# A change to a kernel

A Trainium2 kernel in Tile. Each change is traced through the code before it is run; then its result is given, and at the end why.

## The inputs

From the reference program:

~~~python
D_MODEL = 1024
BATCH = 1
SEQ = 256
DEPTH = 2
GRID_W = 64
CTX_LEN = 256
D_MIX = D_MODEL
MIX_W = D_MIX // 4
EPS = 1e-6
GLA_HEADS = 4
GLA_DK = MIX_W // GLA_HEADS // 2
GLA_DV = MIX_W // GLA_HEADS
GLA_RANK = 16
GLA_GATE_NORM = 16.0
GLA_CHUNK = 16
RET_HEADS = 4
RET_DK = MIX_W // RET_HEADS
RET_DV = MIX_W // RET_HEADS
RET_CHUNK = 64
ROPE_BASE = 10000.0
S5_GROUP_CH = 16
S5_GROUPS = MIX_W // S5_GROUP_CH
S5_STATE = 64
DN_HEADS = 4
DN_DK = MIX_W // DN_HEADS
DN_DV = MIX_W // DN_HEADS
DN_CONV = 5
DN_CHUNK = 64
N_EXPERTS = 16
N_GROUPS = 4
EXPERTS_PER_GROUP = N_EXPERTS // N_GROUPS
TOP_K = 2
D_FF_EXPERT = D_MODEL // 2
N_MOD = 6
D_IN = sum(IN_SIZES)
F32 = jnp.float32
kernel_name = 'hybrid_dit_gla_ret_s5_gdn_moe'
~~~

The reference program's inputs, by name, type and shape:

~~~text
x: float32 [1, 256, 1024]
c: float32 [1, 1024]
ctx: float32 [1, 256, 1024]
c_ctx: float32 [1024]
w_ada: float32 [2, 1024, 6144]
b_ada: float32 [2, 6144]
norm_g: float32 [2, 2, 1024]
w_in: float32 [2, 1024, 3120]
w_out: float32 [2, 1024, 1024]
gla_gk_w: float32 [2, 2, 16, 128]
gla_gk_b: float32 [2, 2, 128]
ret_decay_logit: float32 [2, 2, 4]
s5_lambda_re: float32 [2, 2, 16, 64]
s5_lambda_im: float32 [2, 2, 16, 64]
s5_log_dt: float32 [2, 2, 16]
s5_b_re: float32 [2, 16, 64, 16]
s5_b_im: float32 [2, 16, 64, 16]
s5_c_re: float32 [2, 16, 16, 64]
s5_c_im: float32 [2, 16, 16, 64]
s5_d: float32 [2, 256]
s5_glu_w: float32 [2, 256, 256]
s5_glu_b: float32 [2, 256]
dn_conv_w: float32 [2, 5, 768]
dn_a_log: float32 [2, 2, 4]
dn_dt_bias: float32 [2, 2, 4]
router_w: float32 [1024, 16]
router_b: float32 [16]
moe_w_gate: float32 [2, 16, 1024, 512]
moe_w_up: float32 [2, 16, 1024, 512]
moe_w_down: float32 [2, 16, 512, 1024]
final_norm_g: float32 [1024]
~~~

## The kernel

This version passes the check below. Parts that the changes do not touch are left out, as marked.

~~~python
import numpy as np
import concourse.bass as bass
import concourse.tile as tile
from concourse import mybir
F32 = mybir.dt.float32
F32R = mybir.dt.float32r
BF16 = mybir.dt.bfloat16
I32 = mybir.dt.int32
AF = mybir.ActivationFunctionType
ALU = mybir.AluOpType
AX = mybir.AxisListType
PSUM = bass.MemoryType.PSUM
D = 1024
T = 512
LC = 256
EPS = 1e-6
FLOOR = -43.0
def shape_consts():
    c = {}
    p = np.arange(128)
    u, r = p[:, None], p[None, :]
    c["ident"] = (u == r).astype(np.float32)
# ... lines 23 to 67 left out
EARLY = ("ident", "eps", "ones", "pick")
class Consts:
    def __init__(self, nc, pool, src):
        self.nc, self.src, self.at = nc, src, {}
        blocks = self.blocks()
        widths = [sum(v.shape[1] for n, v in blocks.items() if (n in EARLY) == e) for e in (True, False)]
        self.t = [pool.tile([128, w], F32, name=f"consts{i}") for i, w in enumerate(widths)]
        at = [0, 0]
        for n, v in blocks.items():
            i = int(n not in EARLY)
            self.at[n] = (i, at[i], at[i] + v.shape[1])
            at[i] += v.shape[1]
    @staticmethod
    def blocks():
        b = shape_consts()
        return {n: b[n] for n in sorted(b, key=lambda n: n not in EARLY)}
    def load(self, i):
        a = self.t[0].shape[1]
        self.nc.sync.dma_start(self.t[i], self.src[:, a:] if i else self.src[:, :a])
    def __getitem__(self, k):
        i, a, b = self.at[k]
        return self.t[i][:, a:b]
    @staticmethod
    def array():
        return np.ascontiguousarray(np.concatenate(list(Consts.blocks().values()), axis=1).astype(np.float32))
class K:
    def __init__(self, tc, C, ps, u, sm, ring):
        self.tc, self.nc, self.C, self.ps, self.up, self.sm, self.rp = tc, tc.nc, C, ps, u, sm, ring
        self.eps = C["eps"]
        self.track = "a"
        self.cls, self.at, self.phase = 0, {}, 0
    def bank(self, name, track=None):
        t = track or self.track
        return self.ps.tile([128, 512], F32, name="ps_" + name, tag=t, bufs=BANKS[t])
    def u(self, name, n=1024, track=None):
        t = track or self.track
        return self.up.tile([128, 1024], F32, name=name, tag=t, bufs=TILES[t])[:, :n]
    def order(self, i):
        t = self.tc
        self.at[self.cls] = t.cur_priority
        self.cls = i = i + self.phase
        t.cur_priority = self.at.setdefault(i, int(100000 * i))
    def ring(self, name="ring", which=0):
        return self.rp.tile([128, 2048], F32, name=name, tag=f"ring{which}", bufs=RINGS[which])
    def parts(self, src, name, track="w"):
        n = int(np.prod(src.shape[1:]))
        out = []
        for x in ("hi", "lo"):
            t = self.u(f"{name}_{x}", n, track).bitcast(F32R)[:src.shape[0]]
            if len(src.shape) == 3:
                t = t.rearrange("p (a n) -> p a n", a=src.shape[1])
            out.append(t)
        self.nc.scalar.activation(out[0], src, AF.Copy)
        self.nc.vector.tensor_tensor(out[1], src, out[0].bitcast(F32), ALU.subtract)
        return out
    def exp_ln(self):
        self.tc.keep_in_program_order(self.nc.scalar.preload_act_table_set("natural_log_exp_and_others"))
    def s(self, name, shape, bufs=1):
        return self.sm.tile(shape, F32, name=name, tag=name, bufs=bufs)
def sigmoid(nc, t):
    nc.scalar.activation(t, t, AF.Ln, bias=1.0)
    nc.scalar.activation(t, t, AF.Exp, scale=-1.0)
def gla(k, qT, kT, v, zT, gkw, t0):
    nc, C = k.nc, k.C
    nt = 4 - t0
    q0 = t0 * 128
    NQ = nt * 128
    la = k.u("gla_la").rearrange("p (t n) -> p t n", t=4)
    for half in range(2):
        lo = k.bank("gla")
# ... lines 138 to 164 left out
    S = [{}, {}]
# ... lines 166 to 183 left out
    A = []
# ... lines 185 to 187 left out
    AD = k.u("gla_AD", 4 * nt * 32).rearrange("p (h t r) -> p h t r", h=4, t=nt)
    def level(lv, track=None):
# ... lines 190 to 220 left out
        xs = [level(lv) if lv > 1 else (qT, kT[:, q0:]) for lv in lvs]
# ... lines 222 to 289 left out
def ret(k, qT, kT, v, dlog, t0):
    nc, C = k.nc, k.C
    nt = 4 - t0
    NQ = nt * 128
# ... lines 294 to 319 left out
        pv = p.rearrange("p (a n) -> p a n", a=2)
        xs = x[:, :, o:o + 256]
# ... lines 322 to 327 left out
    for half in range(2):
# ... lines 329 to 335 left out
    S = [{}, {}]
# ... lines 337 to 357 left out
    A = []
# ... lines 359 to 396 left out
def tri_inverse(nc, N, G, X, P):
    def view(t, row, col, n, nr, ncol, step):
        return bass.AP(tensor=t.tensor, offset=t.offset + col * 32 + row,
                       ap=[list(t.ap[0]), [step, n], [32, ncol], [1, nr]])
    nc.vector.tensor_scalar(view(G, 1, 0, 16, 1, 1, 66), view(N, 1, 0, 16, 1, 1, 66), -1.0, None, op0=ALU.mult)
    for b in (2, 4, 8):
        nb = 16 // b
        step = 2 * b * 33
        C, A = view(N, b, 0, nb, b, b, step), view(G, 0, 0, nb, b, b, step)
        B, O = view(G, b, b, nb, b, b, step), view(G, b, 0, nb, b, b, step)
# ... lines 407 to 416 left out
    def dot(eng, out, left, right, nr, ncol, nk, scratch):
        pv = scratch[:, :ncol * nr * nk].rearrange("p (c r k) -> p c r k", c=ncol, r=nr)
        eng.tensor_tensor(pv, left.rearrange("p k r -> p r k")[:, None].to_broadcast([128, ncol, nr, nk]),
                          right[:, :, None].to_broadcast([128, ncol, nr, nk]), ALU.mult)
        if eng is nc.vector:
            eng.tensor_reduce(out, pv, op=ALU.add, axis=AX.X)
        else:
            while nk > 2:
                nk //= 2
                eng.tensor_tensor(pv[:, :, :, :nk], pv[:, :, :, :nk], pv[:, :, :, nk:2 * nk], ALU.add)
            eng.tensor_tensor(out, pv[:, :, :, 0], pv[:, :, :, 1], ALU.add)
# ... lines 428 to 434 left out
def dn(k, dram, xs, cw, gab, prm, t0):
    nc, C = k.nc, k.C
    nt = 4 - t0
    NQ = nt * 128
# ... lines 439 to 474 left out
    def in_rows(y):
        r = k.u("dn_rows")
        for half in range(2):
            p = k.bank("dn")
            for t in range(2):
                for hp in range(2):
                    tt = 2 * half + t
                    o = (2 * t + hp) * 128
                    nc.tensor.transpose(p[:, o:o + 128], y[:, hp, tt * 128:(tt + 1) * 128], C["ident"])
            nc.scalar.activation(r[:, half * 512:half * 512 + 512], p, AF.Copy)
        return r.rearrange("p (t h n) -> p t h n", t=4, h=4)
# ... lines 486 to 509 left out
    pv = p[:, :128].rearrange("p (a t n) -> p a t n", a=4, t=4)
# ... lines 511 to 519 left out
    nb, later, first = t1[:, :, :8], t1[:, :, 8:12], t1[:, :, 12:]
# ... lines 521 to 535 left out
    be = k.s("dn_be", [128, 4, 8])
# ... lines 537 to 550 left out
        pv = p.rearrange("p (q r) -> p q r", q=16)
# ... lines 552 to 579 left out
    ktb, xl = xx[:, :512], xx[:, 512:].rearrange("p (t h r) -> p t h r", t=4, h=4)
# ... lines 581 to 602 left out
        k.track = "a"
    k.order(k.tune["inv"])
    N, G = k.u("dn_N"), k.u("dn_G")
# ... lines 606 to 608 left out
    X = k.u("dn_X")
    X, gb = X[:, :512], X[:, 512:]
    P = [p[:, i:i + 1024] for p in (k.ring("dn_P", 1), k.ring("dn_P", 1)) for i in (0, 1024)]
# ... lines 612 to 621 left out
        k.track = "a"
# ... lines 623 to 643 left out
    xl = xl.rearrange("p t h r -> p (t h) r")
    xe, gq = (x.rearrange("p (q r) -> p q r", q=16) for x in (xx[:, :512], gb))
# ... lines 646 to 651 left out
    pv, xv = (x.rearrange("p (t h) r -> p t h r", t=4) for x in (p, xe))
# ... lines 653 to 669 left out
    for d in range(2):
        f = slice(4 * d, 4 * d + 4)
        VB = vr if d else k.u("dn_VB").rearrange("p (t h n) -> p t h n", t=4, h=4)
        KO.append(kr if d else KO0)
        for out, src, fac, eng in ((KE, kr, eg[:, 0], nc.vector), (VB, vr, be, nc.gpsimd), (KO[d], kr, eg[:, 1], nc.gpsimd)):
# ... lines 675 to 685 left out
        for half in range(2):
# ... lines 687 to 754 left out
    for n in range(8):
        for d in range(2):
# ... lines 757 to 759 left out
            S = sbd[d][n % 2]
# ... lines 761 to 803 left out
def cmul(nc, eng, o, a, b, tmp, neg_im=False):
    eng.tensor_tensor(o[0], a[0], b[0], ALU.mult)
    eng.tensor_tensor(tmp, a[1], b[1], ALU.mult)
    eng.tensor_tensor(o[0], o[0], tmp, ALU.subtract)
    eng.tensor_tensor(o[1], a[0], b[1], ALU.mult)
    eng.tensor_tensor(tmp, a[1], b[0], ALU.mult)
    if neg_im:
        nc.vector.scalar_tensor_tensor(o[1], o[1], -1.0, tmp, op0=ALU.mult, op1=ALU.subtract)
    else:
        eng.tensor_tensor(o[1], o[1], tmp, ALU.add)
def s5_steps(k, lam):
# ... lines 815 to 817 left out
    def w(i):
        return sm[:, i]
    TWO_PI = 6.283185307179586
# ... lines 821 to 858 left out
    for _ in range(3):
# ... lines 860 to 867 left out
def s5(k, dram, dramk, st, get, bc, dskip, gw, gb, t0):
# ... lines 869 to 874 left out
    k.track = "b"
# ... lines 876 to 882 left out
        hi = [pw[:, i, n:n + 1].to_broadcast([128, n, 16]) for i in range(2)]
# ... lines 884 to 887 left out
        pv = pw[:, i].rearrange("p n g -> p g n")
# ... lines 889 to 899 left out
    def spread(eng, name, h, src, a0, pp, neg):
        gs = slice(8 * h, 8 * h + 8)
        o = [k.u(name).rearrange("p (g t c) -> p g t c", g=8, t=8) for _ in range(2)]
        tm = k.u("s5_tm").rearrange("p (g t c) -> p g t c", g=8, t=8)
        cmul(nc, eng, o, [src[:, a0 + i, gs, None].to_broadcast([128, 8, 8, 16]) for i in range(2)],
             [pp[:, i, gs, :, None].to_broadcast([128, 8, 8, 16]) for i in range(2)], tm, neg_im=neg)
        return o
    def matrices(h):
        F = spread(e, "s5_F", h, bbv, 0, pin, False)
# ... lines 909 to 918 left out
        E = spread(v, "s5_E", h, bcv, 2, pout, True)
# ... lines 920 to 945 left out
    W = [k.u("s5_W").rearrange("p (g n) -> p g n", g=16) for _ in range(2)]
    R = k.u("s5_R")
# ... lines 948 to 954 left out
    for n in (1, 2, 4, 8, 16, 32):
        m = min(n, 63 - n)
        cmul(nc, e, [W[i][:, :, n + 1:n + 1 + m] for i in range(2)], [W[i][:, :, 1:m + 1] for i in range(2)],
             [W[i][:, :, n:n + 1].to_broadcast([128, 16, m]) for i in range(2)], tw[:, :, :m])
    yield
    k.track = "b"
# ... lines 961 to 969 left out
    for h in range(2):
        inj, E, Tm = M0 if h == 0 else matrices(1)
        hs = slice(8 * h, 8 * h + 8)
        I = k.u("s5_I").rearrange("p (a g n) -> p a g n", a=2, g=8)
# ... lines 974 to 987 left out
        v.tensor_tensor(I[:, 0], I[:, 0], t[:, 0], ALU.add)
        v.tensor_tensor(I[:, 1], I[:, 1], t[:, 1], ALU.subtract)
        for i in range(2):
            v.tensor_tensor_scan(t[:, i].rearrange("p g n -> p (g n)"), R[:, 512 * h:512 * h + 512],
# ... lines 992 to 995 left out
        e.tensor_tensor(t[:, 1], w[0], t[:, 1], ALU.mult)
        for i, op in ((0, ALU.subtract), (1, ALU.add)):
            v.tensor_tensor(w[i][f, :, 1:], t[f, i, :, :63], I[f, i, :, :63], op)
            x, y1, z1 = (a.rearrange("p g (e n) -> p g e n", e=2) for a in (w[i][b], t[b, i], I[b, i]))
# ... lines 1000 to 1006 left out
        pv = p[:, :8 * nch].rearrange("p (g n) -> p g n", g=8)
# ... lines 1008 to 1025 left out
    k.track = "b"
# ... lines 1027 to 1040 left out
        v.tensor_scalar(x, p[:, :n], gb[:, o:o + 1], FLOOR, op0=ALU.add, op1=ALU.max)
        nc.scalar.activation(x, x, AF.Exp, scale=-1.0)
        sigmoid(nc, x)
        v.tensor_tensor(out[:, o].rearrange("p (n s) -> p s n", s=8), yt[:, o], x.rearrange("p (s n) -> p s n", s=8),
                        ALU.mult)
    yield out
SECTIONS = dict(gq=(0, 128), gk=(128, 256), gv=(256, 512), gg=(512, 768), gz=(768, 800), rq=(800, 1056), rk=(1056, 1312),
                rv=(1312, 1568), rg=(1568, 1824), su=(1824, 2080), dq=(2080, 2336), dk=(2336, 2592), dv=(2592, 2848),
                dg=(2848, 3104), ab=(3104, 3120))
LOADS = (("dk",), ("gz", "ab"), ("dv",), ("dq",), ("gv",), ("gq", "gk"), ("su",), ("rk",), ("rq",), ("rv",), ("gg",), ("dg",),
         ("rg",))
BIG, CAP_BIG, CAP = 6, 128, 64
PARTS = ((3, 6, 3), (8, 0, 0))
VIA = 15
ROWS = CAP * VIA + (CAP_BIG - CAP) * BIG
GROUPS = [(0,)] + [(BIG + 2 * i, i + 1, BIG + 2 * i + 1) for i in range(BIG - 1)]
KEPT = ("gz", "gv", "gqk", "rk", "rv", "rq", "gg", "dg", "rg")
def width(load):
    return sum(SECTIONS[n][1] - SECTIONS[n][0] for n in load)
def small_params(a):
    def per_part(x):
        x = np.asarray(x)
        return np.moveaxis(x.reshape(-1, 128), 1, 0)
    def everywhere(x):
        x = np.asarray(x).reshape(1, -1)
        return np.broadcast_to(x, (128, x.size))
# ... lines 1067 to 1077 left out
    lam = [np.asarray(a[n]).transpose(1, 3, 0, 2) for n in ("s5_lambda_re", "s5_lambda_im")]
    lam.append(np.repeat(np.asarray(a["s5_log_dt"]).transpose(1, 0, 2)[:, None], 64, 1))
    blocks["lam"] = np.stack(lam, 2).reshape(128, 96)
    for i in range(2):
# ... lines 1082 to 1098 left out
def arrays(a):
# ... lines 1100 to 1105 left out
    w = a["w_in"].reshape(2, 8, 128, 3120)
    for j, load in enumerate(LOADS):
        cols = np.concatenate([w[..., SECTIONS[n][0]:SECTIONS[n][1]] for n in load], -1)
        out[f"w_in{j}"] = cols.transpose(0, 2, 1, 3).reshape(2, 128, -1)
# ... lines 1110 to 1112 left out
    d = a["moe_w_down"].reshape(32, 4, 128, 2, 512).transpose(0, 3, 2, 1, 4).reshape(32, 2, 128, 2048)
    out["w_moe"] = np.concatenate([g, u, d], 1)
    gk = np.zeros((2, 33, 256), np.float32)
    gk[:, :16, :128] = a["gla_gk_w"][:, 0]
# ... lines 1117 to 1120 left out
    for n in ("s5_b_re", "s5_b_im"):
        bc.append(np.tile(a[n].transpose(0, 2, 1, 3).reshape(2, 64, 256), (1, 2, 1)))
    for n in ("s5_c_re", "s5_c_im"):
        bc.append(np.tile(a[n].transpose(0, 3, 1, 2).reshape(2, 64, 256), (1, 2, 1)))
# ... lines 1125 to 1127 left out
def mods(k, P, sc, w, mod, layer, part):
# ... lines 1129 to 1139 left out
    nc.vector.tensor_tensor(mod[:, 4 * part:4 * part + 4], q[:, :8].rearrange("p (a b) -> p a b", b=2),
                            P["b_ada"][:, o:o + 4][:, :, None].to_broadcast([128, 4, 2]), ALU.add)
def rstd(k, xT, lo, hi):
    nc, C = k.nc, k.C
    n = hi - lo
    p = k.bank("rstd")
    for r in range(4):
        sq = k.u("sq", 2 * n).rearrange("p (a n) -> p a n", a=2)
        nc.scalar.activation(sq, xT.t[r].rearrange("p (a n) -> p a n", a=2)[:, :, lo:hi], AF.Square)
        for e in range(2):
            j = 2 * (r % 2) + e
# ... lines 1151 to 1160 left out
    def __init__(self, k, name, n, track="w", dt=F32):
        self.n, self.per = n, 1024 // n
        self.t = [k.u(name, track=track).bitcast(dt) for _ in range(8 // self.per)]
    def __call__(self, i, a=0, b=None):
        o = (i % self.per) * self.n
        return self.t[i // self.per][:, o + a:o + (self.n if b is None else b)]
def modulate(k, xT, g, mod, shift, lo, parts):
    nc = k.nc
    n = T - lo
    A = k.s("mod_A", [128, 8, 2], bufs=2)
# ... lines 1171 to 1191 left out
def product3(nc, p, x, w, i, n, step=512):
    m = p.shape[-1]
    for a, b in ((0, 0), (0, 1), (1, 0)):
        for o in range(0, m, step):
            c = slice(o, min(o + step, m))
            nc.tensor.matmul(p[:, c], x[a], w[b][:, c], start=i + a + b + o == 0, stop=i == n - 1 and a == 1,
                             skip_group_check=True)
def project(k, hT, w, load, t0, take, ready=()):
    nc = k.nc
    name = load[0]
    ready = list(ready)
    def parts(src):
        if ready:
            return ready.pop(0)
        k.order(k.tune["split"])
        q = k.parts(src, "wi")
        k.order(k.tune["proj"])
        return q
    def done(*a):
        k.order(k.tune["take"])
        take(*a)
        k.order(k.tune["proj"])
    if name in ("gv", "rv"):
        ws = []
# ... lines 1216 to 1243 left out
def mixers(k, I, P, S, modulated, load_w, between, layer):
    nc, C = k.nc, k.C
    t0 = 2 * layer
    NQ = T - t0 * 128
# ... lines 1248 to 1283 left out
    def proj(name, w=None, ready=()):
        j = [name in load for load in LOADS].index(True)
        project(k, hT, load_w(j) if w is None else w, LOADS[j], t0, take, ready)
    def kept(name, n=1024):
        t = k.u("k_" + name, n)
        nc.sync.dma_start(t, keep[name][:, :n])
        return t
    def two(t):
        return t.rearrange("p (a n) -> p a n", a=2)
    def four(t):
        return t.rearrange("p (t n) -> p t n", t=4)
    def s5_in():
        return got["su"].rearrange("p (h s n) -> p h s n", h=2, s=8)
    def glu_w():
        gw = k.u("glu_w", 512)
        nc.sync.dma_start(gw, I["glu_w"][layer])
        return gw.rearrange("p (h n) -> p h n", h=2)
# ... lines 1301 to 1306 left out
    k.track = "b"
# ... lines 1308 to 1323 left out
        k.track = "a"
        next(m_dn)
        k.track = "b"
# ... lines 1327 to 1340 left out
    k.track = "a"
# ... lines 1342 to 1347 left out
    k.track = "b"
# ... lines 1349 to 1356 left out
    k.track = "a"
    o_dn = norm_gate(k, o_d, two(kept("dg", 2 * NQ)))
    k.order(u["gla"])
    k.track = "b"
    o_gla = norm_gate(k, o, two(kept("gg", 2 * NQ)))
    k.order(u["ret"])
    k.track = "a"
# ... lines 1364 to 1366 left out
    return [o_gla, o_ret, o_s5, o_dn]
def out_project(k, ws, mix, xT, mod, t0):
    nc = k.nc
    q0 = t0 * 128
# ... lines 1371 to 1390 left out
def route(k, h2, P, nt, by_load):
# ... lines 1392 to 1394 left out
    x, sel, ms, oh1, oh2, rank, t = (buf[:, i * 64:i * 64 + nt * 16].rearrange("p (t e) -> p t e", t=nt)
                                     for i in range(7))
# ... lines 1397 to 1400 left out
    pv = p[:, :nt * 16].rearrange("p (t e) -> p t e", t=nt)
# ... lines 1402 to 1410 left out
    v.tensor_scalar(x, pv, FLOOR, None, op0=ALU.max)
# ... lines 1412 to 1423 left out
    def first_max(o, src, w):
        n = src.shape[-1]
        mb = m[:, :, None].to_broadcast([128, nt, n])
        v.tensor_reduce(m, src, op=ALU.max, axis=AX.X)
        v.tensor_tensor(o, src, mb, ALU.is_equal)
        v.tensor_tensor(o, o, w[:, None].to_broadcast([128, nt, n]), ALU.mult)
        v.tensor_reduce(m, o, op=ALU.max, axis=AX.X)
        v.tensor_tensor(o, o, mb, ALU.is_equal)
# ... lines 1432 to 1439 left out
    pv = k.bank("route")[:, :(nt + 1) * 16].rearrange("p (t e) -> p t e", e=16)
# ... lines 1441 to 1446 left out
    mxi = k.sm.tile([128, 1], I32, name="rt_mxi", tag="rt_mxi")
# ... lines 1448 to 1463 left out
    big = k.u("rt_big").rearrange("p (t a e) -> p t a e", t=4, a=16)
    sq = big[:, 0]
    l = k.u("rt_l")
    key, place, base, slots, last = (l[:, i * 16:i * 16 + 16] for i in range(5))
# ... lines 1468 to 1475 left out
    order = k.sm.tile([128, 16], I32, name="rt_order", tag="rt_order")
# ... lines 1477 to 1479 left out
    v.tensor_reduce(rby, big, op=ALU.add, axis=AX.X)
    v.tensor_scalar(base, place, float(BIG), float(CAP_BIG - CAP), op0=ALU.min, op1=ALU.mult)
    v.scalar_tensor_tensor(base, place, float(CAP), base, op0=ALU.mult, op1=ALU.add)
    v.tensor_scalar(slots, place, float(BIG), float(CAP_BIG - CAP), op0=ALU.is_lt, op1=ALU.mult)
    v.tensor_scalar(slots, slots, float(CAP), None, op0=ALU.add)
    v.tensor_tensor(key, cnt, slots, ALU.subtract)
    v.tensor_reduce(mx, key, op=ALU.max, axis=AX.X)
    v.tensor_scalar(mx, mx, 0.0, None, op0=ALU.max)
# ... lines 1488 to 1490 left out
    v.tensor_tensor(t, cw, ok, ALU.mult)
    v.tensor_tensor(cwo, cw, t, ALU.subtract)
    v.scalar_tensor_tensor(rank, pv[:, :nt], -1.0, base[:, None].to_broadcast([128, nt, 16]), op0=ALU.add, op1=ALU.add)
    v.tensor_scalar(rank, rank, float(ROWS - 1), None, op0=ALU.min)
    v.tensor_scalar(last, place, float(VIA), None, op0=ALU.is_lt)
    v.tensor_tensor(ok, ok, last[:, None].to_broadcast([128, nt, 16]), ALU.mult)
# ... lines 1497 to 1500 left out
    wm = k.s("rt_wm", [128, 2, 4])[:, :, :nt]
    for i, oh in enumerate((oh1, oh2)):
        for o, src in ((r, rank), (wm, ok)):
            v.tensor_tensor(t, oh, src, ALU.mult)
            v.tensor_reduce(o[:, i], t, op=ALU.add, axis=AX.X)
    v.tensor_tensor(wm, wm, s, ALU.mult)
    slot = k.sm.tile([128, 2, 4], I32, name="rt_slot", tag="rt_slot")
    v.tensor_copy(slot[:, :, :nt], r)
    return rsel, cwo, mxi, cw, rby, order, slot, wm, wl
def token_rows(k, h2, nt):
    nc, C = k.nc, k.C
    hi, lo = [], []
    for t in range(nt):
        a, b = k.u("h2_hi", track="a"), k.u("h2_lo", track="a")
        hi.append(a.bitcast(F32R))
        lo.append(b.bitcast(F32R))
        for half in range(2):
            p = k.bank("moe", "a")
            for i in range(4):
                nc.tensor.transpose(p[:, i * 128:(i + 1) * 128], h2(4 * half + i, t * 128, (t + 1) * 128), C["ident"])
            c = slice(512 * half, 512 * half + 512)
            nc.scalar.activation(hi[t][:, c], p, AF.Copy)
            nc.vector.tensor_tensor(lo[t][:, c], p, a[:, c], ALU.subtract)
    return hi, lo
def overflow(k, I, h2, xT, mod, cwo, mxi, nt, layer):
    nc, C = k.nc, k.C
    q0 = T - nt * 128
    def add(acc, t):
        c = q0 + t * 128
        s = 1 if c < LC else 0
        for half in range(2):
            p = k.bank("moe")
            for i in range(4):
                o = 512 * half + 128 * i
                nc.tensor.transpose(p[:, i * 128:(i + 1) * 128], acc[:, o:o + 128], C["ident"])
            for i in range(4):
                m = 4 * half + i
                x = xT(m, c, c + 128)
                nc.vector.scalar_tensor_tensor(x, p[:, i * 128:(i + 1) * 128], mod[:, 40 + m, s:s + 1], x, op0=ALU.mult,
                                               op1=ALU.add)
    n = nc.values_load(mxi[:1], min_val=0, max_val=T)
    with k.tc.If(n > 0):
        NT = nt * 128
        acc = [k.u("ov_acc") for _ in range(nt)]
        wt = [k.u("ov_w", track="w") for _ in range(2)]
        for a in acc:
            nc.gpsimd.memset(a, 0.0)
        with k.tc.For_i(0, 16, 1) as e:
            def chunk(i):
                return I["w_moe"][bass.ds(e + 16 * layer, 1), i].rearrange("a p (j n) -> p (a j) n", j=4)
            act = []
            for f in range(4):
                ps = []
                for i in (0, 2):
                    w = wt[i // 2].rearrange("p (j n) -> p j n", j=8)
                    for h in range(2):
                        nc.sync.dma_start(w[:, 4 * h:4 * h + 4], chunk(i + h)[:, :, f * 128:f * 128 + 128])
                    ps.append(k.bank("moe")[:, :NT])
                    for j in range(8):
                        nc.tensor.matmul(ps[-1], w[:, j], h2(j), start=j == 0, stop=j == 7)
                if f % 2 == 0:
                    act.append(k.u("ov_act"))
                a = act[-1][:, (f % 2) * NT:(f % 2 + 1) * NT]
                nc.scalar.activation(a, ps[0], AF.Silu)
                nc.vector.tensor_tensor(a, a, ps[1], ALU.mult)
            for half in range(2):
                c = slice(512 * half, 512 * half + 512)
                for h in range(2):
                    w = wt[h].rearrange("p (j n) -> p j n", j=2)
                    nc.sync.dma_start(w, chunk(4 + half)[:, 2 * h:2 * h + 2])
                    for t in range(nt):
                        p = k.bank("moe")
                        for f in range(2):
                            o = f * NT + t * 128
                            nc.tensor.matmul(p, act[h][:, o:o + 128], w[:, f], start=f == 0, stop=f == 1)
                        nc.vector.scalar_tensor_tensor(acc[t][:, c], p, cwo[:, t, 0:1], acc[t][:, c], op0=ALU.mult,
                                                       op1=ALU.add)
            tmp = k.u("ov_tmp", 64).rearrange("p (t e) -> p t e", t=4)[:, :nt]
            nc.vector.tensor_copy(tmp[:, :, :15], cwo[:, :, 1:])
            nc.vector.tensor_copy(cwo[:, :, :15], tmp[:, :, :15])
        for t in range(nt):
            add(acc[t], t)
class Experts:
    def __init__(self, k, acts):
        self.k, self.nc, self.acts = k, k.nc, acts
    def weights(self, e, i, src):
        k, nc = self.k, self.nc
        if e % 2 == 0:
            w = k.ring("w_moe", i % 2)
            nc.sync.dma_start(w, src)
            return lambda b: w[:, 512 * b:512 * b + 512]
        ws = [k.u("w_moe", track="w") for _ in range(2)]
        for h, w in enumerate(ws):
            nc.sync.dma_start(w, src[:, 1024 * h:1024 * h + 1024])
        return lambda b: ws[b // 2][:, b % 2 * 512:b % 2 * 512 + 512]
    def gather(self, sel, n, hi, lo):
        k, nc = self.k, self.nc
        nt = len(hi)
        xs = [k.u("xe", 4 * n, track="b") for _ in range(2)]
        for m in range(0, 8, 2):
            p = k.bank("gather", self.acts[0])[:, :2 * n]
            for i in range(2):
                ms = slice((m + i) * 128, (m + i + 1) * 128)
                for j, rows in enumerate(hi + lo):
                    nc.tensor.matmul(p[:, i * n:(i + 1) * n], rows[:, ms], sel[j % nt], start=j == 0, stop=j == 2 * nt - 1)
            x = xs[m // 4][:, m % 4 * n:(m % 4 + 2) * n]
            if m % 4:
                nc.scalar.activation(x, p, AF.Copy)
            else:
                nc.vector.tensor_copy(x, p)
        return lambda i, a, b: xs[i // 4][:, i % 4 * n + a:i % 4 * n + b]
    def inward(self, x, cap, weight):
        k, nc = self.k, self.nc
        if cap == 64:
            p = k.bank("up", "p")
            out = [p[:, :256], p[:, 256:]]
        else:
            out = [k.bank("up", "p") for _ in range(2)]
        for j in range(2):
            for half in range(2):
                w = weight(2 * j + half)
                for i in range(4):
                    kw = dict(start=half + i == 0, stop=half * 4 + i == 7, skip_group_check=True)
                    if cap == 64:
                        for c in range(2):
                            nc.tensor.matmul(out[j][64 * c:64 * c + 64], x(4 * half + i),
                                             w(i)[:, 256 * c:256 * c + 256], **kw)
                    else:
                        nc.tensor.matmul(out[j], x(4 * half + i), w(i), **kw)
        return out
    def between(self, pg, pu, cap):
        k, nc, C = self.k, self.nc, self.k.C
        n = 4 * cap
        act = k.u("act", n)
        nc.scalar.activation(act, pg, AF.Silu)
        nc.vector.tensor_tensor(act, act, pu, ALU.mult)
        p = k.bank("actT", self.acts[1])
        for f in range(n // 128):
            nc.tensor.transpose(p[:, f * 128:(f + 1) * 128], act[:, f * 128:(f + 1) * 128], C["ident"])
        aT = k.u("actT", n)
        nc.scalar.activation(aT, p[:, :n], AF.Copy)
        if cap == 64:
            return [aT[:, f * 128 + 64 * c:f * 128 + 64 * c + 64] for c in range(2) for f in range(2)]
        return [aT[:, f * 128:f * 128 + 128] for f in range(4)]
    def outward(self, aT, cap, ds):
        k, nc = self.k, self.nc
        y = k.u("y", 8 * cap)
        if cap == 64:
            p = k.bank("down", self.acts[2])
            for i in range(4):
                for half in range(2):
                    nc.tensor.matmul(p[64 * half:64 * half + 64], aT[i], ds[half](i), start=i == 0, stop=i == 3)
            nc.vector.tensor_copy(y, p)
        else:
            for half in range(2):
                p = k.bank("down", self.acts[2])
                for i in range(4):
                    nc.tensor.matmul(p, aT[i], ds[half](i), start=i == 0, stop=i == 3)
                o = y[:, 512 * half:512 * half + 512]
                if half:
                    nc.vector.tensor_copy(o, p)
                else:
                    nc.scalar.activation(o, p, AF.Copy)
        return y
    def back(self, sel, w):
        k, nc, C = self.k, self.nc, self.k.C
        nt = sel.shape[1]
        s = k.u("back", nt * 128).rearrange("p (t a s) -> p t a s", t=nt, a=2)
        nc.vector.tensor_tensor(s, sel.bitcast(F32)[:, :, None].to_broadcast([128, nt, 2, 64]),
                                w[:, :, None, None].to_broadcast([128, nt, 2, 64]), ALU.mult)
        p = k.bank("back", self.acts[1])
        for t in range(nt):
            nc.tensor.transpose(p[:, t * 128:(t + 1) * 128], s[:, t].rearrange("p a s -> p (a s)"), C["ident"])
        b = k.u("backT", nt * 128)
        nc.vector.tensor_copy(b, p[:, :nt * 128])
        return b
def selection(k, sel, ranks, cap):
    s = [128] + list(sel.shape[1:])
    k.nc.vector.tensor_tensor(sel, k.C["row_f"][:, None, None, :cap].to_broadcast(s), ranks[:, :, :, None].to_broadcast(s),
                              ALU.is_equal)
def moe(k, I, P, S, h2, xT, mod, between):
    nc, C = k.nc, k.C
    nt = 4
    k.track = "b"
    rsel, cwo, mxi, cw, rby, order, slot, wm, wl = route(k, h2, P, nt, True)
    hi, lo = token_rows(k, h2, nt)
    X = Experts(k, "aba")
    def gather(group):
        n = sum(CAP_BIG if r < BIG else CAP for r in group)
        sel = k.u("sel", nt * n).bitcast(F32R).rearrange("p (t s) -> p t s", t=nt)
        at, o = {}, 0
        for r in sorted(group):
            c = CAP_BIG if r < BIG else CAP
            at[r] = (o, o + c)
            o += c
        bigs, small = [r for r in group if r < BIG], sorted(r for r in group if r >= BIG)
        for r in bigs:
            selection(k, sel[:, :, None, slice(*at[r])], (rby if r else rsel)[:, :, r:r + 1], CAP_BIG)
        if small:
            o = at[small[0]][0]
            selection(k, sel[:, :, o:].rearrange("p t (g s) -> p t g s", s=CAP), rby[:, :, small[0]:small[-1] + 1], CAP)
        x = X.gather([sel[:, t] for t in range(nt)], n, hi, lo)
        return [(r, at[r][1] - at[r][0], lambda i, a=at[r]: x(i, *a), sel[:, :, slice(*at[r])]) for r in group]
    first = [X.weights(0, i, I["w_moe"][0, i]) for i in range(6)]
    todo = gather(GROUPS[0])
    overflow(k, I, h2, xT, mod, cwo, mxi, nt, 0)
    _, at = nc.values_load_multi_w_load_instructions(order[:1, 1:], engines=(mybir.EngineType.SP,), min_val=0, max_val=15)
    turn = [r for group in GROUPS for r in group]
    def weight(r, i):
        if not r:
            return first[i]
        return X.weights(turn.index(r), i, I["w_moe"][bass.ds(at[r - 1], 1), i].rearrange("a p n -> p (a n)"))
    groups = list(GROUPS[1:])
    before = []
    pu = X.inward(todo[0][2], todo[0][1], lambda i: weight(todo[0][0], i))
    for e in range(16):
        r, cap, _, sel = todo.pop(0)
        aT = X.between(*pu, cap)
        if len(todo) < 2 and groups:
            todo += gather(groups.pop(0))
        ds = [weight(r, 4 + half) for half in range(2)]
        if todo:
            pu = X.inward(todo[0][2], todo[0][1], lambda i: weight(todo[0][0], i))
        y = X.outward(aT, cap, ds)
        if e == 15:
            back = X.back(sel, wl)
            k.exp_ln()
            k.order(7)
            between(PARTS[0][2], True)
            k.order(6)
            break
        o = CAP * r + (CAP_BIG - CAP) * min(r, BIG)
        if cap == CAP:
            for half in range(2):
                nc.scalar.dma_start(S["Y"][o:o + cap, 512 * half:512 * half + 512], y[64 * half:64 * half + 64])
        else:
            nc.scalar.dma_start(S["Y"][o:o + cap], y)
        if e == 14:
            for t in range(nt):
                ya, yb = k.u("ya", track="a"), k.u("yb", track="a")
                for i, o in ((0, ya), (1, yb)):
                    nc.gpsimd.indirect_dma_start(out=o, out_offset=None, in_=S["Y"],
                                                 in_offset=bass.IndirectOffsetOnAxis(ap=slot[:, i, t:t + 1], axis=0))
                nc.scalar.activation(ya, ya, AF.Copy, scale=wm[:, 0, t:t + 1])
                nc.vector.scalar_tensor_tensor(ya, yb, wm[:, 1, t:t + 1], ya, op0=ALU.mult, op1=ALU.add)
                before.append(ya)
    ps = [k.bank("last", "aaaabbpp"[m]) for m in range(8)]
    for m in range(4):
        for half in range(2):
            hs = slice(64 * half, 64 * half + 64)
            nc.tensor.matmul(ps[4 * half + m], y[hs, m * 128:(m + 1) * 128], back[hs], start=True, stop=False,
                             skip_group_check=True)
    for t in range(nt):
        for m, p in enumerate(ps):
            nc.tensor.matmul(p[:, t * 128:(t + 1) * 128], before[t][:, m * 128:(m + 1) * 128], C["ident"], start=False,
                             stop=True, skip_group_check=True)
    for s in (1, 0):
        a, b = (0, LC) if s else (LC, T)
        for m, p in enumerate(ps):
            x = xT(m, a, b)
            nc.vector.scalar_tensor_tensor(x, p[:, a:b], mod[:, 40 + m, s:s + 1], x, op0=ALU.mult, op1=ALU.add)
def moe_last(k, I, P, h2, xT, mod):
    nc = k.nc
    nt, NT = 2, 256
    q0 = T - NT
    k.track = "b"
    rsel, cwo, mxi, cw = route(k, h2, P, nt, False)
    hi, lo = token_rows(k, h2, nt)
    X = Experts(k, "bbb")
    def gather(e):
        sel = k.u("sel", nt * 4 * CAP).bitcast(F32R).rearrange("p (t g s) -> p t g s", t=nt, g=4)
        selection(k, sel, rsel[:, :, e:e + 4], CAP)
        x = X.gather([sel[:, t].rearrange("p g s -> p (g s)") for t in range(nt)], 4 * CAP, hi, lo)
        return [(lambda i, a=g * CAP: x(i, a, a + CAP), sel[:, :, g]) for g in range(4)]
    todo = gather(0)
    first = [[X.weights(e, i, I["w_moe"][16 + e, i]) for i in range(n)] for e, n in ((0, 6), (1, 4))]
    overflow(k, I, h2, xT, mod, cwo, mxi, nt, 1)
    ps = [k.bank("last", "a") for _ in range(4)]
    ps = [ps[m // 2][:, m % 2 * NT:(m % 2 + 1) * NT] for m in range(8)]
    def weight(e, i):
        return first[e][i] if e < 2 and i < len(first[e]) else X.weights(e, i, I["w_moe"][16 + e, i])
    pu = X.inward(todo[0][0], CAP, lambda i: weight(0, i))
    for e in range(16):
        _, sel = todo.pop(0)
        aT = X.between(*pu, CAP)
        b = X.back(sel, cw[:, :, e])
        if len(todo) == 2 and e < 12:
            todo += gather(e + 3)
        ds = [weight(e, 4 + half) for half in range(2)]
        if todo:
            pu = X.inward(todo[0][0], CAP, lambda i: weight(e + 1, i))
        y = X.outward(aT, CAP, ds)
        for m in range(4):
            for half in range(2):
                hs = slice(64 * half, 64 * half + 64)
                nc.tensor.matmul(ps[4 * half + m], y[hs, m * 128:(m + 1) * 128], b[hs], start=e + m % 2 == 0, stop=e == 15,
                                 skip_group_check=True)
    k.exp_ln()
    for m, p in enumerate(ps):
        x = xT(m, q0, T)
        nc.vector.scalar_tensor_tensor(x, p, mod[:, 40 + m, 0:1], x, op0=ALU.mult, op1=ALU.add)
def trunk(tc, I, out):
    nc = tc.nc
    from contextlib import ExitStack
    with ExitStack() as st:
        pool = lambda n, b, **kw: st.enter_context(tc.tile_pool(name=n, bufs=b, **kw))
        pp, ring, u, sm = pool("pp", 1), pool("ring", 1), pool("u", 1), pool("sm", 1)
        ps, dr = pool("ps", 1, space=PSUM), pool("dr", 1, space=bass.MemoryType.DRAM)
        nc.scalar.preload_act_table_set("natural_log_exp_and_others")
        shapes = {n: x.shape[1] for n, x in small_params(None).items()}
        P, o = {}, 0
        pt = pp.tile([128, sum(shapes.values())], F32, name="params")
# ... lines 1813 to 1816 left out
        C = Consts(nc, pp, I["consts"])
        C.load(0)
        k = K(tc, C, ps, u, sm, ring)
        def load(src, n=2048, which=0, queue=nc.sync):
            w = k.ring(which=which)
            queue.dma_start(w[:, :n], src)
            return w
        def rows(src):
            x = Rows(k, "xT", T, "b")
            for i, t in enumerate(x.t):
                nc.sync.dma_start(t, src[:, 1024 * i:1024 * i + 1024])
            return x
        xT = rows(I["xT"])
        mod = [pp.tile([128, 48, 2], F32, name=f"mod{i}") for i in range(2)]
        S = dict(dram=[dr.tile([128, 1024], F32, name=f"scratch{i}") for i in range(4)],
                 dram5=[dr.tile([16, 8, 240], F32, name=f"scratch5{i}") for i in range(2)],
                 xT=dr.tile([128, 4096], F32, name="xT_kept"),
                 keep=[{n: dr.tile([128, 1024], F32, name=f"keep_{n}{i}") for n in KEPT} for i in range(2)],
                 Y=dr.tile([ROWS, 1024], F32, name="Y"))
        S["s5"] = s5_steps(k, P["lam"].rearrange("p (a g) -> p a g", a=3))
        sc = pp.tile([128, 8, 32], F32, name="sc")
# ... lines 1838 to 1843 left out
        nc.vector.tensor_tensor(sc[:, :, :2], cv.rearrange("p (i s) -> p i s", s=2), cs.rearrange("p (i s) -> p i s", s=2),
                                ALU.mult)
        assert 4 + sum(map(sum, PARTS)) == 24
        todo = [(i, j) for i in range(2) for j in range(12)]
        def condition(first=False, both=False):
            i, j = todo.pop(0)
            src = [I["w_ada"][12 * i + j, h] for h in range(2)]
            if first and j == 3:
                w = [[k.u("w_ada", track="w") for _ in range(2)] for _ in src]
                for ts, x in zip(w, src):
                    for a, t in enumerate(ts):
                        nc.sync.dma_start(t, x[:, 1024 * a:1024 * a + 1024])
                w = [[t[:, o:o + 512] for t in ts for o in (0, 512)] for ts in w]
            else:
                w = [load(x, which=h * (first or both)) for h, x in enumerate(src)]
                w = [[t[:, 512 * i:512 * i + 512] for i in range(4)] for t in w]
            mods(k, P, sc, w, mod[i], i, j)
        for _ in range(4):
            condition(True)
        for layer in range(2):
# ... lines 1864 to 1866 left out
            def load_w(j):
                late = layer and LOADS[j][0] in ("dk", "gz", "dv", "dq")
                n = 8 * width(LOADS[j])
                return load(I[f"w_in{j}"][layer], n, queue=nc.gpsimd if late else nc.sync)[:, :n].rearrange("p (i n) -> p i n", i=8)
            def between(n, both=False):
                for _ in range(n):
                    condition(both=both)
            def modulated():
                k.track = "a"
                return modulate(k, xT, g[:, layer, 0], mod[layer], 0, 0, True)
            if layer:
                for i, t in enumerate(xT.t):
                    nc.sync.dma_start(S["xT"][:, 1024 * i:1024 * i + 1024], t)
            mix = mixers(k, I, P, S, modulated, load_w, between, layer)
            ws = [load(I["w_out"][4 * layer + i], which=i % 2).rearrange("p (i n) -> p i n", i=8) for i in range(4)]
            xT = rows(S["xT"] if layer else I["xT"])
            out_project(k, ws, mix, xT, mod[layer], t0)
# ... lines 1884 to 1892 left out
        k.track = "b"
# ... lines 1894 to 1900 left out
TUNE = (
# ... lines 1902 to 1906 left out
TILES = dict(a=9, b=12, w=12)
BANKS = dict(a=4, b=2, p=2)
RINGS = (3, 3)
def build(nc, shapes):
    I = {n: nc.dram_tensor("in_" + n, list(s), F32, kind="ExternalInput").ap() for n, s in shapes.items()}
    out = nc.dram_tensor("out", [128, 2048], F32, kind="ExternalOutput").ap()
    with tile.TileContext(nc, schedule_with_timeline_sim=True) as tc:
        trunk(tc, I, out)
def kernel(**inputs):
    import concourse.bacc as bacc
    from concourse.bass_utils import run_bass_kernel_spmd
    arr = arrays(inputs)
    nc = bacc.Bacc("TRN2", target_bir_lowering=False, num_devices=1)
    build(nc, {n: x.shape for n, x in arr.items()})
    r = run_bass_kernel_spmd(nc, [{"in_" + n: x for n, x in arr.items()}], core_ids=[0])
    o = r.results[0]["out"]
    return np.ascontiguousarray(o.reshape(128, 8, 256).transpose(2, 1, 0).reshape(1, 256, 1024))
~~~

## The check

Each version is built for the chip and then run in the instruction-level simulator with its race detector on. The run must end, and the outputs must be finite and agree with the reference within bounds. A version can fail by a data race, a semaphore race, a deadlock, NaN or inf, wrong values, a read of memory that it has not written, or a refusal by the build. The simulator fills memory that was never written with NaN and refuses most reads of bytes that still belong to an earlier tile. Tile gives a tile its slot at its first write; tiles of one tag take their slots in the order in which the code first writes them, while other ready work may be reordered; a deadlock over slots is found when the kernel is built.

## Change 1, to the kernel above

~~~diff
--- before.py
+++ after.py
@@ -1050,7 +1050,7 @@
 LOADS = (("dk",), ("gz", "ab"), ("dv",), ("dq",), ("gv",), ("gq", "gk"), ("su",), ("rk",), ("rq",), ("rv",), ("gg",), ("dg",),
          ("rg",))
 BIG, CAP_BIG, CAP = 6, 128, 64
-PARTS = ((3, 6, 3), (8, 0, 0))
+PARTS = ((6, 6, 0), (8, 0, 0))
 VIA = 15
 ROWS = CAP * VIA + (CAP_BIG - CAP) * BIG
 GROUPS = [(0,)] + [(BIG + 2 * i, i + 1, BIG + 2 * i + 1) for i in range(BIG - 1)]
@@ -1583,32 +1583,52 @@
 class Experts:
     def __init__(self, k, acts):
         self.k, self.nc, self.acts = k, k.nc, acts
-    def weights(self, e, i, src):
+    def weights(self, i, src, home=0, cap=64):
         k, nc = self.k, self.nc
-        if e % 2 == 0:
-            w = k.ring("w_moe", i % 2)
-            nc.sync.dma_start(w, src)
-            return lambda b: w[:, 512 * b:512 * b + 512]
-        ws = [k.u("w_moe", track="w") for _ in range(2)]
-        for h, w in enumerate(ws):
-            nc.sync.dma_start(w, src[:, 1024 * h:1024 * h + 1024])
-        return lambda b: ws[b // 2][:, b % 2 * 512:b % 2 * 512 + 512]
-    def gather(self, sel, n, hi, lo):
+        if home:
+            ws = [k.u("w_moe", track="w") for _ in range(2)]
+            for h, w in enumerate(ws):
+                nc.sync.dma_start(w, src[:, 1024 * h:1024 * h + 1024])
+            return lambda b: ws[b // 2][:, b % 2 * 512:b % 2 * 512 + 512]
+        w = k.ring("w_moe", i % 2)
+        nc.sync.dma_start(w, src)
+        return (lambda b: w[:, 512 * b:512 * b + 512]) if cap == 64 else w
+    def split(self, w):
+        k = self.k
+        q = [k.parts(w[:, c:c + 1024], "w_moe") for c in (0, 1024)]
+        return lambda b: tuple(x[:, b % 2 * 512:b % 2 * 512 + 512] for x in q[b // 2])
+    def gather(self, sel, n, hi, lo, big=0):
         k, nc = self.k, self.nc
         nt = len(hi)
-        xs = [k.u("xe", 4 * n, track="b") for _ in range(2)]
+        m0 = n - big
+        per = min(8, 1024 // m0) if m0 else 8
+        xs = [k.u("xe", per * m0, track="b") for _ in range(8 // per)] if m0 else []
+        if big:
+            xh, xl = k.u("xe_hi", track="w"), k.u("xe_lo", track="w").bitcast(F32R)
+            xr = xh.bitcast(F32R)
         for m in range(0, 8, 2):
             p = k.bank("gather", self.acts[0])[:, :2 * n]
             for i in range(2):
                 ms = slice((m + i) * 128, (m + i + 1) * 128)
                 for j, rows in enumerate(hi + lo):
                     nc.tensor.matmul(p[:, i * n:(i + 1) * n], rows[:, ms], sel[j % nt], start=j == 0, stop=j == 2 * nt - 1)
-            x = xs[m // 4][:, m % 4 * n:(m % 4 + 2) * n]
-            if m % 4:
-                nc.scalar.activation(x, p, AF.Copy)
-            else:
-                nc.vector.tensor_copy(x, p)
-        return lambda i, a, b: xs[i // 4][:, i % 4 * n + a:i % 4 * n + b]
+            pv = p.rearrange("p (i s) -> p i s", i=2)
+            if big:
+                c = slice(m * big, (m + 2) * big)
+                o = [x[:, c].rearrange("p (i s) -> p i s", i=2) for x in (xr, xh, xl)]
+                nc.scalar.activation(o[0], pv[:, :, :big], AF.Copy)
+                nc.vector.tensor_tensor(o[2], pv[:, :, :big], o[1], ALU.subtract)
+            if m0:
+                x = xs[m // per][:, m % per * m0:(m % per + 2) * m0].rearrange("p (i s) -> p i s", i=2)
+                if m % 4:
+                    nc.scalar.activation(x, pv[:, :, big:], AF.Copy)
+                else:
+                    nc.vector.tensor_copy(x, pv[:, :, big:])
+        def block(i, a, b):
+            if b <= big:
+                return tuple(x[:, i * big + a:i * big + b] for x in (xr, xl))
+            return xs[i // per][:, i % per * m0 + a - big:i % per * m0 + b - big]
+        return block
     def inward(self, x, cap, weight):
         k, nc = self.k, self.nc
         if cap == 64:
@@ -1626,8 +1646,11 @@
                             nc.tensor.matmul(out[j][64 * c:64 * c + 64], x(4 * half + i),
                                              w(i)[:, 256 * c:256 * c + 256], **kw)
                     else:
-                        nc.tensor.matmul(out[j], x(4 * half + i), w(i), **kw)
+                        self.product(out[j], x(4 * half + i), w(i), half + i == 0, half * 4 + i == 7)
         return out
+    def product(self, o, x, w, start, stop):
+        for a, b in ((0, 0), (1, 0), (0, 1)):
+            self.nc.tensor.matmul(o, x[a], w[b], start=start and a + b == 0, stop=stop and b == 1, skip_group_check=True)
     def between(self, pg, pu, cap):
         k, nc, C = self.k, self.nc, self.k.C
         n = 4 * cap
@@ -1637,11 +1660,14 @@
         p = k.bank("actT", self.acts[1])
         for f in range(n // 128):
             nc.tensor.transpose(p[:, f * 128:(f + 1) * 128], act[:, f * 128:(f + 1) * 128], C["ident"])
-        aT = k.u("actT", n)
-        nc.scalar.activation(aT, p[:, :n], AF.Copy)
+        aT = k.u("actT", n if cap == 64 else 2 * n)
         if cap == 64:
+            nc.scalar.activation(aT, p[:, :n], AF.Copy)
             return [aT[:, f * 128 + 64 * c:f * 128 + 64 * c + 64] for c in range(2) for f in range(2)]
-        return [aT[:, f * 128:f * 128 + 128] for f in range(4)]
+        hi, lo = (aT.bitcast(F32R)[:, i:i + n] for i in (0, n))
+        nc.scalar.activation(hi, p, AF.Copy)
+        nc.vector.tensor_tensor(lo, p, aT[:, :n], ALU.subtract)
+        return [(hi[:, f * 128:f * 128 + 128], lo[:, f * 128:f * 128 + 128]) for f in range(4)]
     def outward(self, aT, cap, ds):
         k, nc = self.k, self.nc
         y = k.u("y", 8 * cap)
@@ -1655,7 +1681,7 @@
             for half in range(2):
                 p = k.bank("down", self.acts[2])
                 for i in range(4):
-                    nc.tensor.matmul(p, aT[i], ds[half](i), start=i == 0, stop=i == 3)
+                    self.product(p, aT[i], ds[half](i), i == 0, i == 3)
                 o = y[:, 512 * half:512 * half + 512]
                 if half:
                     nc.vector.tensor_copy(o, p)
@@ -1699,17 +1725,19 @@
         if small:
             o = at[small[0]][0]
             selection(k, sel[:, :, o:].rearrange("p t (g s) -> p t g s", s=CAP), rby[:, :, small[0]:small[-1] + 1], CAP)
-        x = X.gather([sel[:, t] for t in range(nt)], n, hi, lo)
+        x = X.gather([sel[:, t] for t in range(nt)], n, hi, lo, CAP_BIG * len(bigs))
         return [(r, at[r][1] - at[r][0], lambda i, a=at[r]: x(i, *a), sel[:, :, slice(*at[r])]) for r in group]
-    first = [X.weights(0, i, I["w_moe"][0, i]) for i in range(6)]
+    first = [X.weights(i, I["w_moe"][0, i], cap=CAP_BIG) for i in range(6)]
+    first[0] = X.split(first[0])
     todo = gather(GROUPS[0])
     overflow(k, I, h2, xT, mod, cwo, mxi, nt, 0)
     _, at = nc.values_load_multi_w_load_instructions(order[:1, 1:], engines=(mybir.EngineType.SP,), min_val=0, max_val=15)
-    turn = [r for group in GROUPS for r in group]
     def weight(r, i):
         if not r:
-            return first[i]
-        return X.weights(turn.index(r), i, I["w_moe"][bass.ds(at[r - 1], 1), i].rearrange("a p n -> p (a n)"))
+            return X.split(first[i]) if i else first[i]
+        cap = CAP_BIG if r < BIG else CAP
+        w = X.weights(i, I["w_moe"][bass.ds(at[r - 1], 1), i].rearrange("a p n -> p (a n)"), cap=cap)
+        return X.split(w) if r < BIG else w
     groups = list(GROUPS[1:])
     before = []
     pu = X.inward(todo[0][2], todo[0][1], lambda i: weight(todo[0][0], i))
@@ -1773,12 +1801,12 @@
         x = X.gather([sel[:, t].rearrange("p g s -> p (g s)") for t in range(nt)], 4 * CAP, hi, lo)
         return [(lambda i, a=g * CAP: x(i, a, a + CAP), sel[:, :, g]) for g in range(4)]
     todo = gather(0)
-    first = [[X.weights(e, i, I["w_moe"][16 + e, i]) for i in range(n)] for e, n in ((0, 6), (1, 4))]
+    first = [[X.weights(i, I["w_moe"][16 + e, i], e % 2) for i in range(n)] for e, n in ((0, 6), (1, 4))]
     overflow(k, I, h2, xT, mod, cwo, mxi, nt, 1)
     ps = [k.bank("last", "a") for _ in range(4)]
     ps = [ps[m // 2][:, m % 2 * NT:(m % 2 + 1) * NT] for m in range(8)]
     def weight(e, i):
-        return first[e][i] if e < 2 and i < len(first[e]) else X.weights(e, i, I["w_moe"][16 + e, i])
+        return first[e][i] if e < 2 and i < len(first[e]) else X.weights(i, I["w_moe"][16 + e, i], e % 2)
     pu = X.inward(todo[0][0], CAP, lambda i: weight(0, i))
     for e in range(16):
         _, sel = todo.pop(0)
~~~

### Trace

1. The hunks in order:
- `PARTS` goes from `((3, 6, 3), (8, 0, 0))` to `((6, 6, 0), (8, 0, 0))`. It touches `condition`, ring tags 0 and 1, and when `mod` is filled.
- `Experts.weights` takes `(i, src, home, cap)`. Every expert of layer 0 now uses `ring0`/`ring1`, and a capacity of 128 returns the raw ring tile.
- `split` is new: two `k.parts` calls, four tiles of tag `w`, in F32R pairs.
- `gather` takes `big`: `xe_hi`/`xe_lo` in tag `w`, and `xe` in tag `b` for the small experts only.
- `inward`/`outward` use `product` for capacity 128. `between` writes a hi/lo pair into one `actT` tile.
- `moe` and `moe_last` get new calls, and `turn` is removed.

2. Are the modulation parts still complete in time? The start runs four conditions. Layer 0 formerly reached 7, 13 and 16; now it reaches 10, 16 and 16. Each old milestone is met or passed, and layer 1 adds 8, giving 24, so `assert 4 + sum(map(sum, PARTS)) == 24` holds. In `moe`, `between(PARTS[0][2], True)` runs zero trips. The call sites of the first two numbers are left out. Each `condition` with `first` and `both` false loads two ring 0 tiles and `mods` reads them before the next trip, so a larger trip count adds no tiles held at once.

3. Does every caller match the new `weights` signature? In `moe`, `X.weights(i, I["w_moe"][0, i], cap=CAP_BIG)` gives `home=0` and a [128, 2048] tile. `X.split(first[0])` replaces the first entry. `weight(0, 0)` returns it unsplit again, and `weight(0, 1..5)` splits once each. For `r=6`, `cap=64` gives a function of b; for `r=1`, cap is 128 and `split(w)` follows. In `moe_last`, `e % 2` lands in `home` with cap 64, so both branches return functions. `turn` has no remaining printed reader. This closes.

4. Do the ring tags hold? `first` puts i=0,2,4 in ring 0 and i=1,3,5 in ring 1, exactly three each. `split(first[0])` reads one and frees it. At e=0 the remaining five are split before `inward` of rank 6 loads anything in code order. At e=1, rank 6 holds i=4 in ring 0 and i=5 in ring 1 as `ds`. `inward` of rank 1 then loads i=0,1,2,3, two per ring, beside the one held, and each is released by its split. At e=2, `ds` of rank 1 is split, so no ring tile stays held. For rank 7 followed by rank 8, one per ring is held and two stream: three at most. The peak fits `RINGS = (3, 3)`.

5. Can tag `w` with 12 slots deadlock? The printed `Rows` has default `track="w"`; an h2 of width 512 would be `8 // 2 = 4` tiles, read until `overflow` ends. The `modulate` body is left out, so this count is an assumption. Before `overflow` there are 4 for h2, 4 for `split(first[0])`, 2 for `xe_hi`/`xe_lo`, and 2 for `ov_w`: 12 exactly. `moe_last` gives a comparison: 2 for h2, 8 for four loads of expert 1, and 2 for `ov_w`, also 12, with `TILES` at `w=12`.

6. And after `overflow`? h2 and `ov_w` go free, leaving 6 used. `inward(0)` splits i=1 (4 more, 10), then i=2 after the tiles of i=0 are read. At e=0, `gather` of (6,1,7) takes 2 and `ds` takes 8: 10 while `xe` of rank 0 is already read. `inward(6)` takes no `w` tile, and `outward` releases 8. At e=1, `inward(1)` holds 2 plus 4 per split. At e=2, with todo of length 1, `gather` of (8,2,9) takes 2 after `inward(1)` has read the old pair, `ds` takes 8, and `inward(7)` takes none. A big rank is always followed by a small one in `GROUPS`, so 8 for `ds` never meets a second set of splits. The last group (14,5,15) ends the same way with no new gather. Code order is therefore feasible in every tag counted.

7. Does tag `b` grow? For group (0,), `m0=0` and `xs=[]`; for the others, `m0=128`, `per=8`, one tile, where two were used. `actT` stays one tile, now 1024 wide for capacity 128. Pressure falls.

8. Are the indices of `gather` right? Group (6,1,7): sorted ranks give 1→(0,128), 6→(128,192), 7→(192,256), n=256, big=128. At m=0, p is 512 columns, viewed [128,2,256]; the big part goes to columns 0:256 of the pair and the rest to `xs[0][:, 0:256]`. At m=6 both go to 768:1024. `block(i,0,128)` gives columns i*128 to i*128+128 of both; `block(i,192,256)` reads i*128+64 to i*128+128. With group (0,), p is 256 columns and all are big. In `moe_last`, big=0, m0=256, per=4, two tiles as before, and `b <= 0` is never true. Every column read has been written.

9. Are the operands legal and the sums complete? ACT writes `xr` as F32R from PSUM; VectorE reads PSUM and `xh`, one PSUM input, which the Trainium skill's PSUM page permits, and writes F32R `xl`. `parts` does the same from SBUF. In `between`, n=512: hi is 0:512 and lo is 512:1024 of a 1024-wide tile, and `p` is a whole bank of 512. All matmul pairs of `product` are F32R with F32R, [128,128] against [128,512], one bank.

10. Are the accumulation flags right? `product` issues (0,0),(1,0),(0,1). `start` is true only for the first of the first block and `stop` only for the last of the last block. `inward` sums 8 blocks into each of two separate `up` banks; `outward` sums 4 into its own bank. Only one first matmul clears the written bits, as the Trainium skill's PSUM page requires of a group.

11. Does precision suffer? The sum is hi·hi + lo·hi + hi·lo; only lo·lo is dropped, the same three terms as `product3`. The products stay close to fp32 in size of error.

12. Could there be an unordered access? The new tiles are all pool tiles with tracked reads and writes, through `bitcast` views of the same tile. The reads of `Y` and the dynamic weight index `at[r - 1]` are unchanged.

13. Weighing: no fault follows from the printed lines. The riskiest new access is the `w` allocation around `overflow`, at 12 of 12, closed by `TILES = dict(a=9, b=12, w=12)` provided h2 takes four tiles. A residual risk lies in the unprinted `modulate` and in where the conditions run. The forecast is a pass, with a slot deadlock the next likeliest result.

Verdict before the run: it passes the check (chance of passing: 84 in 100).

### Result

The version passed the check. It also gave the right result on a Trainium2 chip.

## Why change 1 passed

A near version deadlocked:

~~~text
DeadlockException: Deadlock detected!
Tile w_hi_5153 (needed by I-5154, InstActivation from kernel.py::1602) is waiting for a slot of tag 'w' of pool 'u' (bufs=12); all of that tag's slots are held by h2_4913, h2_4914, h2_4915, h2_4916, w_hi_5121, w_hi_5124, w_hi_5129, w_hi_5132, w_hi_5137, w_hi_5140, w_hi_5145, w_hi_5148.
If the tiles on a line above must be live at the same time, raise bufs= for their tag or give some of them another tag.
  line 1951, in kernel: build(nc, {n: x.shape for n, x in arr.items()})
  line 1944, in build: with tile.TileContext(nc, schedule_with_timeline_sim=True) as tc:
~~~

From that version to this one:

~~~diff
--- before.py
+++ after.py
@@ -1593,14 +1593,9 @@
         w = k.ring("w_moe", i % 2)
         nc.sync.dma_start(w, src)
-        if cap == 64:
-            return lambda b: w[:, 512 * b:512 * b + 512]
-        his, lo = [], w.bitcast(F32R)
-        for h in range(2):
-            c = slice(1024 * h, 1024 * h + 1024)
-            t = k.u("w_hi", track="w")
-            his.append(t.bitcast(F32R))
-            nc.scalar.activation(his[-1], w[:, c], AF.Copy)
-            nc.vector.tensor_tensor(lo[:, c], w[:, c], t, ALU.subtract)
-        return lambda b: (his[b // 2][:, b % 2 * 512:b % 2 * 512 + 512], lo[:, 512 * b:512 * b + 512])
+        return (lambda b: w[:, 512 * b:512 * b + 512]) if cap == 64 else w
+    def split(self, w):
+        k = self.k
+        q = [k.parts(w[:, c:c + 1024], "w_moe") for c in (0, 1024)]
+        return lambda b: tuple(x[:, b % 2 * 512:b % 2 * 512 + 512] for x in q[b // 2])
     def gather(self, sel, n, hi, lo, big=0):
         k, nc = self.k, self.nc
@@ -1734,4 +1729,5 @@
         return [(r, at[r][1] - at[r][0], lambda i, a=at[r]: x(i, *a), sel[:, :, slice(*at[r])]) for r in group]
     first = [X.weights(i, I["w_moe"][0, i], cap=CAP_BIG) for i in range(6)]
+    first[0] = X.split(first[0])
     todo = gather(GROUPS[0])
     overflow(k, I, h2, xT, mod, cwo, mxi, nt, 0)
@@ -1739,7 +1735,8 @@
     def weight(r, i):
         if not r:
-            return first[i]
-        return X.weights(i, I["w_moe"][bass.ds(at[r - 1], 1), i].rearrange("a p n -> p (a n)"),
-                         cap=CAP_BIG if r < BIG else CAP)
+            return X.split(first[i]) if i else first[i]
+        cap = CAP_BIG if r < BIG else CAP
+        w = X.weights(i, I["w_moe"][bass.ds(at[r - 1], 1), i].rearrange("a p n -> p (a n)"), cap=cap)
+        return X.split(w) if r < BIG else w
     groups = list(GROUPS[1:])
     before = []
~~~

The tightest place is tag `w` before `overflow` has finished reading h2. `first[0] = X.split(first[0])` splits one chunk there. The other five stay as raw ring tiles, three per ring tag counting chunk 0, until `return X.split(first[i]) if i else first[i]` splits them after `overflow` in code order. The sum is 4 (h2) + 4 (the split) + 2 (`xe_hi`, `xe_lo`) + 2 (`ov_w`) = 12, exactly `w=12`.

The near version took two `w_hi` tiles inside `weights` for each capacity-128 chunk. The six calls in `first` would need 12 beside the four h2 tiles, or 16. Its message lists four `h2` and eight `w_hi` holders, which is chunks 0 to 3; the waiting ninth `w_hi` is likely chunk 4's first half. Those eight are last read by the first `inward`, and h2 is read by `overflow`; both stand later in the code than the blocked write. First writes within a tag follow code order, and both readers need `w` tiles first written after the blocked one (`xe_hi`/`xe_lo` for `inward`, `ov_w` for `overflow`), so no slot could come free.

The rule is the stated slot rule for tiles of one tag, and the message shows it at work.

The trace in hindsight. Steps 5 and 6 decided it: 12 of 12 before `overflow`, then at most 10 at the `ds` of a big rank. The near version's four `h2` holders settle step 5's assumption that h2 takes four `w` slots, made because `modulate` is left out. The pass settles the deadlock doubt of step 13.

Step 4 is false in "At e=0 the remaining five are split": the `inward` ahead of the loop splits chunks 1, 2 and 3, and only 4 and 5 are split at e=0. All five still precede rank 6's loads, so its ring peak of three stands.

Step 2 rested partly on left-out call sites of the first two `PARTS` numbers; the pass supports it. The counts of steps 5 and 6 agree when recomputed.

To carry over. When preloaded weights gain a split copy, add the copies of every preloaded chunk to the tiles of that tag that a later reader still holds, here h2 until `overflow`. Check whether each split stands before or after that reader in code order.
